# A change to a kernel

A Trainium2 kernel in raw Bass. Each change is traced through the code before it is run; then its result is given, and at the end why.

## The inputs

From the reference program:

~~~python
D_MODEL = 1024
BATCH = 1
SEQ = 1024
DEPTH = 1
N_META = 16
D_MIX = D_MODEL
EPS = 1e-6
N_ATTN_HEADS = 8
ATTN_HEAD_DIM = 64
D_ATTN = N_ATTN_HEADS * ATTN_HEAD_DIM
Q_RANK = 256
KV_RANK = 128
N_IDX_HEADS = 4
IDX_DIM = 64
TOPK_MAX = 256
Q_BLOCK = 128
N_REL_BUCKETS = 32
REL_MAX_DIST = 128
N_GDN_HEADS = 4
GDN_HEAD_DIM = 128
D_GDN = N_GDN_HEADS * GDN_HEAD_DIM
CONV_WIDTH = 4
CHUNK = 64
IN_PROJ_SPLITS = (Q_RANK, KV_RANK, IDX_DIM, N_IDX_HEADS, D_ATTN, D_GDN, D_GDN, D_GDN, D_GDN, N_GDN_HEADS, N_GDN_HEADS)
D_IN_PROJ = Q_RANK + KV_RANK + IDX_DIM + N_IDX_HEADS + D_ATTN + 4 * D_GDN + 2 * N_GDN_HEADS
kernel_name = "hybrid_dsa_gdn_parallel_heads"
_drawn_inputs = setup_inputs
def setup_inputs(seed: int = 0) -> dict:
    key = jax.random.key(seed)
    ks = jax.random.split(key, 20)
    nrm = jax.random.normal
    x = nrm(ks[0], (BATCH, SEQ, D_MODEL), jnp.float32)
    meta_tokens = nrm(ks[1], (N_META, D_MODEL), jnp.float32)
    rel_bias_table = 0.5 * nrm(ks[2], (N_REL_BUCKETS, N_ATTN_HEADS), jnp.float32)
    norm_gain = 1.0 + 0.02 * nrm(ks[3], (DEPTH, D_MODEL), jnp.float32)
    w_in = nrm(ks[4], (DEPTH, D_MODEL, D_IN_PROJ), jnp.float32) * D_MODEL ** -0.5
    cq_norm_gain = 1.0 + 0.02 * nrm(ks[5], (DEPTH, Q_RANK), jnp.float32)
    ckv_norm_gain = 1.0 + 0.02 * nrm(ks[6], (DEPTH, KV_RANK), jnp.float32)
    w_uq = nrm(ks[7], (DEPTH, Q_RANK, D_ATTN), jnp.float32) * Q_RANK ** -0.5
    w_ukv = nrm(ks[8], (DEPTH, KV_RANK, 2 * D_ATTN), jnp.float32) * KV_RANK ** -0.5
    w_q_idx = nrm(ks[9], (DEPTH, Q_RANK, N_IDX_HEADS * IDX_DIM), jnp.float32) * Q_RANK ** -0.5
    q_norm_gain = 1.0 + 0.02 * nrm(ks[10], (DEPTH, ATTN_HEAD_DIM), jnp.float32)
    k_norm_gain = 1.0 + 0.02 * nrm(ks[11], (DEPTH, ATTN_HEAD_DIM), jnp.float32)
    conv_w = nrm(ks[12], (DEPTH, CONV_WIDTH, 3 * D_GDN), jnp.float32) * CONV_WIDTH ** -0.5
    a_log = jnp.log(jax.random.uniform(ks[13], (DEPTH, N_GDN_HEADS), jnp.float32, minval=1.0, maxval=16.0))
    dt = jnp.exp(jax.random.uniform(ks[14], (DEPTH, N_GDN_HEADS), jnp.float32,
                                    minval=math.log(1e-3), maxval=math.log(1e-1)))
    dt_bias = dt + jnp.log(-jnp.expm1(-dt))
    gdn_norm_gain = 1.0 + 0.02 * nrm(ks[15], (DEPTH, GDN_HEAD_DIM), jnp.float32)
    w_out = nrm(ks[16], (DEPTH, D_MIX, D_MODEL), jnp.float32) * D_MIX ** -0.5
    return {"x": x, "meta_tokens": meta_tokens, "rel_bias_table": rel_bias_table, "norm_gain": norm_gain,
            "w_in": w_in, "cq_norm_gain": cq_norm_gain, "ckv_norm_gain": ckv_norm_gain, "w_uq": w_uq,
            "w_ukv": w_ukv, "w_q_idx": w_q_idx, "q_norm_gain": q_norm_gain, "k_norm_gain": k_norm_gain,
            "conv_w": conv_w, "a_log": a_log, "dt_bias": dt_bias, "gdn_norm_gain": gdn_norm_gain,
            "w_out": w_out}
def setup_inputs(seed=0):
    import zlib
    import numpy as np
    out = dict(_drawn_inputs(seed))
    spreads = {}
    factors = {'rel_bias_table': 3.254,
     'norm_gain': 4.288,
     'cq_norm_gain': 8.0,
     'ckv_norm_gain': 8.0,
     'q_norm_gain': 8.0,
     'k_norm_gain': 8.0,
     'gdn_norm_gain': 7.46}
    for name, (base, spread) in spreads.items():
        noise = np.random.default_rng([zlib.crc32(name.encode()), seed]).standard_normal(out[name].shape)
        drawn = base * np.exp(spread * noise) if base else spread * noise
        out[name] = __import__('jax').numpy.asarray(drawn.astype(out[name].dtype))
    for name, factor in factors.items():
        out[name] = (out[name] * factor).astype(out[name].dtype)
    return out
~~~

## The kernel

This version passes the check below. Parts that the changes do not touch are left out, as marked.

~~~python
import math
from contextlib import ExitStack
import concourse.bass as bass
import numpy as np
from concourse import mybir
F32 = mybir.dt.float32
BF16 = mybir.dt.bfloat16
I32 = mybir.dt.int32
ALU = mybir.AluOpType
ACT = mybir.ActivationFunctionType
AX = mybir.AxisListType
D, SEQ, META, EPS = 1024, 1024, 16, 1e-6
T = META + SEQ
HA, DA = 8, 64
HG, DG = 4, 128
HI = 4
TOPK = 256
CONV = 4
NB = SEQ // 128
NT = NB + 1
ROWS = [META] + [128] * NB
OFF = [0] + [META + 128 * i for i in range(NB)]
KEYS = [META + 128 * (i + 1) for i in range(NB)]
SC0 = [sum(KEYS[:i]) for i in range(NB + 1)]
KD = D // 128
NA = 460
CHUNKS = [(0, 272), (272, 656), (656, 1040)]
FILL = -1.0e30
LOWEST = -3.0e38
TOPBITS = 32
N_REL = 32
SKEW = 383
def rel_onehot():
    dist = np.arange(SKEW, dtype=np.int32)[::-1] - 127
    n = np.maximum(dist, 0)
    nf = np.maximum(n, 1).astype(np.float32)
    large = 16 + (np.log(nf / 16) / math.log(128 / 16) * 16).astype(np.int32)
    bucket = np.where(n < 16, n, np.minimum(large, 31))
    out = np.zeros((N_REL, SKEW), np.float32)
    out[bucket, np.arange(SKEW)] += 1.0
    out[N_REL - 1, :] -= 1.0
    return out
LEVELS = [2, 4, 8, 16, 32, 64]
PRE = ["nat", "rb", "kk"] + [f"{c}{l}" for l in LEVELS for c in "xy"] + ["w"]
def levels(t):
    return LEVELS[:3] if t == 0 else LEVELS
REC = [["0v"], ["0os"], ["0o0"], ["0yt", "1v"], ["0c"], ["1os", "0o1"], ["0o2"], ["0o3", "0fin"], ["1o0"], ["1yt"], ["1c"],
       ["1o1"], ["1o2"], ["1o3", "1fin"]]
def rec_stages(tiles):
    return [[(tiles[int(r[0])], r[1:]) for r in line
             if int(r[0]) < len(tiles) and (tiles[int(r[0])] or r[1:] in ("v", "os"))] for line in REC]
def stage_order():
    order, last = [], []
    for tiles in [(0, 1), (2, 3), (4, 5), (6, 7), (8,)]:
        for n, stage in enumerate(PRE):
            order += [(t, stage) for t in tiles if stage[0] not in "xy" or int(stage[1:]) in levels(t)]
            order += last[n] if n < len(last) else []
        last = rec_stages(tiles)
    return order + sum(last, [])
def pe_steps(t, stage):
    return {"nat": ["kn", "vn"], "os": ["o", "s"] if t else ["s"], "o0": [], "o1": [], "o2": [], "o3": ["out"],
            "fin": [], "c": []}.get(stage, [stage])
def dve_steps(t, stage):
    if stage[0] == "y" and stage != "yt":
        l = int(stage[1:])
        return ([f"tc{l}"] + ["tf16"] * (l == 16) + [f"ttc{l}"] if l <= 16 else ["tf32"] * (l == 32)) + [f"ttf{l}"]
    return {"nat": ["kbe", "kdec", "bv"], "rb": ["ga", "gq"],
            "kk": ["at", "aq", "t0", "t1", "t2", "t3", "tc1", "ttc1", "ttf1"], "v": ["vnew"],
            "os": ["s0", "s1", "s2", "s"] if t else ["s"], "yt": ["y0", "y1", "y2", "y"], "c": ["yt"],
            "fin": ["out"]}.get(stage, [])
def act_steps(t, stage):
    if stage[0] == "x":
        return [stage]
    return {"rb": [f"{g}{h}" for g in ("ga", "gq") for h in range(4)] + (["eq"] if t else []), "w": ["w"],
# ... lines 75 to 92 left out
def hybrid(nc, x, meta, rel, norm_gain, w_in, g_cq, g_ckv, w_uq, w_ukv, w_qi, g_qn, g_kn, conv_w, a_log,
           dt_bias, g_gdn, w_out, onehot, out):
    ctx = ExitStack()
    with ctx:
        def sb(name, shape, dt=F32):
            return ctx.enter_context(nc.sbuf_tensor(name, shape, dt))
        def sem(name):
            return ctx.enter_context(nc.semaphore(name))
        areaH = sb("areaH", [128, KD * T])
        areaW = sb("areaW", [128, 2 * KD * 512])
        areaC = sb("areaC", [128, 12 * (CONV - 1 + T)])
        areaQ = sb("areaQ", [128, 4 * SEQ + 4 * T + NT * 512])
        scores = sb("scores", [128, SC0[NB]])
        tmp = sb("tmp", [128, 2 * T])
        staging = sb("staging", [128, T])
        zst = staging[:, 0:1024].rearrange("p (s n) -> p s n", s=2)
        junk = sb("junk", [128, T], BF16)
        class Area:
            def __init__(self, ap):
                self.ap, self.at = ap, 0
            def take(self, *shape):
                n = int(np.prod(shape))
                v = self.ap[:, self.at:self.at + n]
                self.at += n
                assert self.at <= self.ap.shape[1], (self.at, self.ap.shape)
# ... lines 118 to 148 left out
        free = [ar[:, 512 * j:512 * j + 512] for ar in (areaQ[:, :], areaH[:, :], scores[:, :], tmp[:, :],
# ... lines 150 to 155 left out
        zG, ygdn, yT, yA, xres = a.take(2, 512), a.take(2, 512), a.take(4, 128), a.take(2, 4, 128), a.take(2, D)
        kdec, bv, TTf, wT, qd, aq = (blocks(4) for _ in range(6))
        kbe, AT, ATm0, ATm1, Tf, Xf = (blocks(2) for _ in range(6))
        ATm = [ATm0, ATm1]
        compact = [free.pop(0) for _ in range(2)]
        TTc, Tc, Xc = ([b[:, 128 * j:128 * j + 128].rearrange("p (h t) -> p h t", h=HG) for b in compact]
                       for j in range(3))
        vnew, S = blocks(2)
        a = Area(tmp)
        R = a.take(2, T)
        cum = tmp[:, 0:T]
        eqb = tmp[:, T:2 * T].bitcast(BF16)
        eq, drop = eqb[:, 0:T], eqb[:, T:2 * T]
        bias = tmp[:, 0:HA * 256].rearrange("p (h m) -> p h m", h=HA)
        a = Area(sb("scalars", [128, 560])[:, :])
        t1, t2 = a.take(NT, 8), a.take(NT, 8)
        lnb, gg, dec, tot = a.take(NT, 4), a.take(NT, 4), a.take(NT, 4), a.take(NT, 4)
        rv1, rv2, cb = a.take(NT, 4), a.take(NT, 4), a.take(NT, 4)
        skbe, skd, beta, cd = a.take(NT, 4), a.take(NT, 4), a.take(NT, 4), a.take(NT, 4)
        so, ro = a.take(4), a.take(4)
        small = sb("small", [128, 1500])
        s = Area(small)
        ident, triu, ones = s.take(128), s.take(128), s.take(128)
        maskS, maskI = s.take(128), s.take(128)
        ic, negc1 = s.take(32), s.take(32)
        gain = s.take(KD)
        gc = s.take(3)
        gq8, gk = s.take(1), s.take(1)
        epst = s.take(1)
        cw = s.take(CONV, 12)
        alog, dtb = s.take(HG), s.take(HG)
        ggd = s.take(128)
        ss, rx = s.take(NT), s.take(NT)
        st, rc = s.take(2, 2), s.take(2, 2)
        ssk, rk = s.take(2, 16), s.take(2, 16)
        widx = s.take(NT, 4)
        ba = s.take(NT, 8)
        cnt, need = s.take(8), s.take(8)
        mx, nm = s.take(HA * NB, 2), s.take(HA * NB)
        rs = s.take(HA * NB)
# ... lines 196 to 204 stand in the diff
        ps = ctx.enter_context(nc.psum_tensor("ps", [128, 8, 512], F32))
        pf = ps[:, :, :].rearrange("p b n -> p (b n)")
        skew_d = nc.dram_tensor("skew_scratch", [HA, 128 * SKEW], F32).ap()
        za_d = nc.dram_tensor("gate_a_scratch", [NB, 128, 4, 128], F32).ap()
        zg_d = nc.dram_tensor("gate_g_scratch", [SEQ, 512], F32).ap()
        oa_d = nc.dram_tensor("attn_scratch", [NB, 128, 512], F32).ap()
        s_gain, s_par, s_small, s_const, s_dconst = sem("gains_in"), sem("params_in"), sem("lat_weights_in"), sem("consts"), sem("dve_consts")
        s_w = [sem("w_in0"), sem("w_in1")]
        s_x = [sem("x_in0"), sem("x_in1")]
        s_rx, s_xn, s_xT, s_hn = sem("x_rstd"), sem("x_scaled"), sem("x_turned"), sem("hT_ready")
        s_al = sem("act_own")
        s_pA, s_rc, s_c1, s_cn, s_cT, s_ceD, s_ceA = (sem(n) for n in (
            "projA_done", "c_rstd", "c_copied", "c_scaled", "c_turned", "cT_ready", "kiT_ready"))
        s_kq, s_kqn, s_kqT, s_kTe, s_qTe, s_v = (sem(n) for n in (
# ... lines 219 to 225 stand in the diff
        s_ch, s_che, s_pad, s_tap, s_prod, s_cvP, s_cvD, s_cve = (sem(n) for n in (
            "chan_done", "chan_ready", "pads_zero", "conv_first_tap", "conv_products", "conv_sums_pool", "conv_sums_dve", "conv_ready"))
        s_S, s_red, s_far, s_nm, s_P, s_mbn, s_PT, s_PTe, s_o, s_on, s_ri, s_dg = (sem(n) for n in (
            "logits", "row_max", "row_max_far", "neg_max", "probs", "bias_mask", "probs_turned", "probsT_ready",
            "attn_out", "attn_gated", "sum_reciprocal", "sum_diagonal"))
        s_meta = sem("meta_logits_read")
        s_PTa = sem("probsT_ready_act")
        s_za, s_oo = [sem("za_in0"), sem("za_in1")], sem("attn_stored")
        s_sqk, s_ssq, s_gd, s_ga, s_gp = (sem(n) for n in (
            "k_squared", "sumsq_dots", "gates_dve", "gates_act", "gates_pe"))
        g_pe, g_dve, g_act, g_pool = sem("gdn_pe"), sem("gdn_dve"), sem("gdn_act"), sem("gdn_pool")
# ... lines 237 to 243 stand in the diff
            return ap.unsqueeze(2).broadcast_to([n, heads, width])
        def all_heads(ap, n, width=128, heads=HG):
            return ap.unsqueeze(1).broadcast_to([n, heads, width])
        def pieces(n):
            return [(j, min(j + 512, n)) for j in range(0, n, 512)]
        def split(i):
            return META if KEYS[i] > 1024 else 0
        def rounds(i):
            tiles = list(range(i + 2))
            return [tiles[j:j + 4] for j in range(0, len(tiles), 4)]
        def copy_round(copy, n, rr, tiles):
            src = ps[:, 6 + rr % 2, :].rearrange("p (k t) -> p k t", k=4)
            if tiles[0] == 0:
                copy(pT[0:META, n % 2, 0, :], src[0:META, 0, :])
                return copy(pT[:, n % 2, 1:len(tiles), :], src[:, 1:len(tiles), :])
            return copy(pT[:, n % 2, tiles[0]:tiles[-1] + 1, :], src[:, 0:len(tiles), :])
        ROUND0 = [0]
        for i in range(NB):
            for h in range(HA):
                ROUND0.append(ROUND0[-1] + len(rounds(i)))
        def turned(r):
            return ((s_PTe, r // 2 + 1) if r % 2 == 0 else (s_PTa, r // 2 + 1))
        zc = 452
        GROUPS = [None, zc, zc + 2048, zc + 512, zc + 1024, zc + 1536, None, None]
        WFREE = {2: (s_pA, NT), 3: (s_z, NB), 4: (s_z, 2 * NB), 5: (s_ch, 12), 6: (s_ch, 24), 7: (s_ch, 36)}
        CONV_POOL = 10
        def conv_sum(m):
            return (s_cvP, 6 * (m + 1)) if m < CONV_POOL else (s_cvD, 3 * (m + 1 - CONV_POOL))
        H2 = T // 2
        def half(k):
            lo = H2 * (k % 2)
            return staging[:, lo:lo + H2], conv[:, 11, 3 + lo:3 + lo + H2]
        GATES = [(2 * t, 2 * t + 1) for t in range(6)] + [(12,), (13,), (14,), (15,)]
        COPIES_FIRST = 4 * HA
        SQ0 = 3 * HA
        G_ABS, G_GG, G_DEC = 5, 8, 21
        G_SSQ, G_CB, G_ALL = 22, 27, 29
        ctx.enter_context(nc.allow_non_contiguous_dma(reason="gains and conv taps, a few KB, go one to a partition"))
        block = ctx.enter_context(nc.Block())
        @block.sync
        def _(sp):
# ... lines 285 to 333 left out
            sp.wait_ge(s_pen, NB)
# ... lines 335 to 367 left out
        def _(pool):
# ... lines 369 to 376 left out
                (alog, a_log[0].partition_broadcast(128)),
                (dtb, dt_bias[0].partition_broadcast(128)),
                (ggd, g_gdn[0].partition_broadcast(128)),
                (relt[:, :], rel),
            ] + [(cw[:, j, :], conv_w[0, j].rearrange("(m p) -> p m", p=128)) for j in range(CONV)]
            for dst, src in par[0:3]:
                pool.dma_start(dst, src).then_inc(s_gain, 16)
            done = [0]
            def link(ins):
                done[0] += 1
                ins.then_inc(s_const, 1)
                pool.wait_ge(s_const, done[0])
            link(nc.gpsimd.memset(ones, 1.0))
            sel = nc.gpsimd.affine_select
            link(nc.gpsimd.memset(ident, 0.0))
            link(sel(out=ident, in_=ident, compare_op=ALU.not_equal, fill=1.0, base=0, pattern=[[-1, 128]],
                     channel_multiplier=1))
            for dst, src in par[3:]:
                pool.dma_start(dst, src).then_inc(s_par, 16)
            link(sel(out=triu, in_=ones, compare_op=ALU.is_ge, fill=0.0, base=0, pattern=[[1, 128]],
                     channel_multiplier=-1))
            link(nc.gpsimd.memset(maskS, 0.0))
            link(sel(out=maskI, in_=maskS, compare_op=ALU.is_ge, fill=FILL, base=0, pattern=[[1, 128]],
                     channel_multiplier=-1))
            link(sel(out=maskS, in_=maskS, compare_op=ALU.is_gt, fill=FILL, base=0, pattern=[[1, 128]],
                     channel_multiplier=-1))
            for n, l in enumerate(LEVELS):
                m = masks[:, n, :].rearrange("p (b f) -> p b f", f=2 * l)
                link(sel(out=m, in_=ones.rearrange("p (b f) -> p b f", f=2 * l), compare_op=ALU.is_ge, fill=0.0,
                         base=0, pattern=[[-2 * l, 128 // (2 * l)], [0, 2 * l]], channel_multiplier=1))
                link(sel(out=m, in_=m, compare_op=ALU.is_ge, fill=0.0, base=l - 1,
                         pattern=[[2 * l, 128 // (2 * l)], [0, 2 * l]], channel_multiplier=-1))
            m = masks[:, 6, :].rearrange("p (b f) -> p b f", f=32)
            link(sel(out=m, in_=ones.rearrange("p (b f) -> p b f", f=32), compare_op=ALU.is_ge, fill=0.0, base=0,
                     pattern=[[-32, 4], [0, 32]], channel_multiplier=1))
            link(sel(out=m, in_=m, compare_op=ALU.is_ge, fill=0.0, base=31, pattern=[[32, 4], [0, 32]],
                     channel_multiplier=-1))
            link(nc.gpsimd.memset(ssq, 1.0))
            assert done[0] == N_CONST, done
            for i in range(1, NB):
                sc = scores[:, SC0[i + 1] - 128:SC0[i + 1]]
                pool.wait_ge(s_acc, HI * i)
                sel(out=sc, in_=sc, compare_op=ALU.is_ge, fill=LOWEST, base=0, pattern=[[-1, 128]],
                    channel_multiplier=1).then_inc(s_caus, 1)
            pool.wait_ge(s_che, 1)
            nc.gpsimd.memset(conv[:, :, 0:3], 0.0).then_inc(s_pad, 1)
            for m in range(CONV_POOL):
                pool.wait_ge(s_tap, m + 1)
                for k in range(2 * (CONV - 1)):
                    pool.wait_ge(s_prod, 6 * m + k + 1)
                    if k >= 2:
                        pool.wait_ge(s_cvP, 6 * m + k - 1)
                    sums, prod = half(k)
                    nc.gpsimd.tensor_tensor(sums, sums, prod, ALU.add).then_inc(s_cvP, 1)
            for i in range(NB):
                sc = scores[:, SC0[i + 1] - 128:SC0[i + 1]]
                pool.wait_ge(s_pen, i + 1)
                sel(out=sc, in_=sc, compare_op=ALU.is_ge, fill=FILL, base=0, pattern=[[-1, 128]],
                    channel_multiplier=1).then_inc(s_mb, 1)
            pool.wait_ge(s_mb, NB)
            pool.wait_ge(s_bias, 16 * HA)
            pool.wait_ge(s_ch, 36)
            for n in range(HA * NB):
                i, h = n // HA, n % HA
                near = 144 if i == 0 else 256
                if n >= 2:
                    pool.wait_ge(s_red, n - 1)
                nc.gpsimd.tensor_tensor(mbn[:, n % 2, 0:near], scores[:, SC0[i + 1] - near:SC0[i + 1]],
                                        bias[:, h, 256 - near:256], ALU.add).then_inc(s_mbn, 1)
                t = (n - SQ0) // 3
                if n >= SQ0 and (n - SQ0) % 3 == 0 and t < NT:
                    if t == 0:
                        pool.wait_ge(s_cve, 12)
                    else:
                        pool.wait_ge(s_ssq, t)
                    v = conv[:, 0:8, 3 + OFF[t]:3 + OFF[t] + ROWS[t]]
                    o = sqk.rearrange("p (m t) -> p m t", m=8)[:, :, 0:ROWS[t]]
                    nc.gpsimd.tensor_tensor(o, v, v, ALU.mult).then_inc(s_sqk, 1)
            pool.wait_ge(s_on, NB)
            pool.wait_ge(s_oo, 16 * NB)
            def mask(t, k):
                l = levels(t)[k]
                nc.gpsimd.tensor_tensor(ATm[k % 2][t % 2], AT[t % 2], all_heads(masks[:, LEVELS.index(l), :], 128),
                                        ALU.mult).then_inc(g_pool, 1)
            for t, stage in ORDER:
                if stage == "rb" and t:
                    pool.wait_ge(g_act, AC(t, "eq"))
                    q = qd[t % 4]
                    nc.gpsimd.tensor_tensor(q, q, conv[:, 0:4, 3 + OFF[t]:3 + OFF[t] + 128],
                                            ALU.mult).then_inc(g_pool, 1)
                if stage == "kk":
                    pool.wait_ge(g_dve, DV(t, "at"))
# ... lines 469 to 477 left out
                if stage == "w" and t:
# ... lines 479 to 481 left out
                    nc.gpsimd.tensor_tensor(z4, z4, all_heads(ggd, 128), ALU.mult).then_inc(g_pool, 1)
        @block.scalar
        def _(act):
# ... lines 485 to 491 left out
            act.wait_ge(s_dconst, N_DCONST)
            def x_rstd(t):
                n = ROWS[t]
                act.wait_ge(s_x[t % 2], 16 * (t // 2 + 1))
                link(A(junk[0:n, 0:D], xin[0:n, t % 2, :], ACT.Square, accum_out=ss[0:n, t:t + 1]))
                link(A(rx[0:n, t:t + 1], ss[0:n, t:t + 1], ACT.Ln, scale=1.0 / D, bias=epst[0:n]))
                A(rx[0:n, t:t + 1], rx[0:n, t:t + 1], ACT.Exp, scale=-0.5).then_inc(s_rx, 1)
            def latents(t):
# ... lines 500 to 504 left out
                A(junk[0:n, 0:256], ps[0:n, b, 0:256], ACT.Square, scale=1 / 16,
                  accum_out=st[0:n, t % 2, 0:1])
                link(A(junk[0:n, 256:384], ps[0:n, b, 256:384], ACT.Square, scale=128 ** -0.5,
                       accum_out=st[0:n, t % 2, 1:2]))
# ... lines 509 to 534 left out
            for n in range(HI * (NB - 1)):
# ... lines 536 to 539 left out
                A(R[:, n % 2, 0:KEYS[i]], pf[:, 1536 * (n % 2):1536 * (n % 2) + KEYS[i]], ACT.Relu).then_inc(s_relu, 1)
# ... lines 541 to 545 left out
            def norm_kq(t):
                n = ROWS[t]
                act.wait_ge(s_kq, t + 1)
                for h in range(16):
                    ins = A(sq2[0:n, 64 * h:64 * h + 64], pf[0:n, 64 * h:64 * h + 64], ACT.Square, scale=1 / 8,
                            accum_out=ssk[0:n, t % 2, h:h + 1])
# ... lines 552 to 607 left out
            def probabilities(n):
                nk = KEYS[n // HA]
                act.wait_ge(s_nm, n + 1)
                A(L[:, n % 3, 0:nk], L[:, n % 3, 0:nk], ACT.Exp, bias=nm[:, n:n + 1],
                  accum_out=rs[:, n:n + 1]).then_inc(s_P, 1)
# ... lines 613 to 641 left out
            for t, stage in ORDER:
                n, s_, r_ = ROWS[t], t % 2, t % 4
                if stage == "rb":
                    for name, buf in (("ga", AT[s_]), ("gq", aq[r_])):
                        act.wait_ge(g_dve, DV(t, name))
                        for h in range(HG):
                            A(buf[0:n, h, 0:n], buf[0:n, h, 0:n], ACT.Exp, bias=cb[0:n, t, h:h + 1]).then_inc(g_act, 1)
                    if t:
                        if t >= 5:
                            act.wait_ge(g_pe, PE(t - 4, "o"))
                        A(qd[r_], heads(2 * s_ + 1), ACT.Exp).then_inc(g_act, 1)
                if stage[0] == "x":
                    act.wait_ge(g_pe, PE(t, stage))
                    if int(stage[1:]) <= 16:
                        nc.scalar.copy(Xc[s_], ps[:, 2 * s_, 0:128].rearrange("p (h t) -> p h t", h=HG)).then_inc(g_act, 1)
                    else:
                        nc.scalar.copy(Xf[s_], heads(2 * s_)).then_inc(g_act, 1)
                if stage == "w":
                    act.wait_ge(g_pe, PE(t, "w"))
                    if t >= 5:
                        act.wait_ge(g_pe, PE(t - 4, "v"))
                    nc.scalar.copy(wT[r_][:, :, 0:n], heads(2 * s_)[:, :, 0:n]).then_inc(g_act, 1)
                if stage == "os" and t:
                    act.wait_ge(g_pe, PE(t, "o"))
                    if t > 1:
                        act.wait_ge(g_dve, DV(t - 1, "y"))
                    for h in range(HG):
                        A(junk[:, 128 * h:128 * h + 128], ps[:, 5, 128 * h:128 * h + 128], ACT.Square,
                          scale=DG ** -0.5, accum_out=so[:, h:h + 1]).then_inc(g_act, 1)
                    act.wait_ge(g_act, AC(t, "so3"))
                    A(ro, so, ACT.Ln, bias=epst).then_inc(g_act, 1)
                    act.wait_ge(g_act, AC(t, "ln"))
                    A(ro, ro, ACT.Exp, scale=-0.5).then_inc(g_act, 1)
        @block.vector
        def _(dve):
            V = nc.vector
            d = [0]
            def dlink(ins):
                d[0] += 1
                ins.then_inc(s_dconst, 1)
                dve.wait_ge(s_dconst, d[0])
# ... lines 683 to 690 stand in the diff
                V.tensor_scalar(xin[0:n, t % 2, :], xin[0:n, t % 2, :], rx[0:n, t:t + 1], None, ALU.mult).then_inc(s_xn, 1)
            def h_turned(t):
                n = ROWS[t]
                for b in range(2):
                    dve.wait_ge(s_xT, 2 * t + b + 1)
                    bank = ps[:, 2 * (t % 2) + b, :].rearrange("p (k t) -> p k t", k=4)[:, :, 0:n]
                    V.tensor_tensor(hT[:, 4 * b:4 * b + 4, tok(t)], bank, per_head(gain[:, 4 * b:4 * b + 4], 128, n, 4),
                                    ALU.mult).then_inc(s_hn, 1)
            def scale_c(t):
                n, b = ROWS[t], 4 + t % 2
                dve.wait_ge(s_rc, t + 1)
                if t >= 2:
                    dve.wait_ge(s_cT, t - 1)
                V.tensor_scalar(cn[0:n, t % 2, 0:256], ps[0:n, b, 0:256], rc[0:n, t % 2, 0:1], None, ALU.mult)
                V.tensor_scalar(cn[0:n, t % 2, 256:384], ps[0:n, b, 256:384], rc[0:n, t % 2, 1:2], None,
                                ALU.mult).then_inc(s_cn, 1)
            def c_turned(t):
                n = ROWS[t]
                dve.wait_ge(s_cT, t + 1)
                dve.wait_ge(s_ceA, t + 1)
                src = ps[:, 6 + t % 2, 0:384].rearrange("p (k t) -> p k t", k=3)[:, :, 0:n]
                V.tensor_tensor(cT[:, :, tok(t)], src, per_head(gc, 128, n, 3), ALU.mult).then_inc(s_ceD, 1)
            for t in range(NT + 3):
                if t < NT:
                    scale_x(t)
                if t == 1:
                    dve.wait_ge(s_gain, 48)
                if 1 <= t <= NT:
                    h_turned(t - 1)
                if 2 <= t < NT + 2:
                    scale_c(t - 2)
                if t >= 3:
                    c_turned(t - 3)
            dve.wait_ge(s_par, N_PAR)
            V.tensor_scalar(gq8, gq8, DA ** -0.5, None, ALU.mult).then_inc(s_tl, 1)
            dve.wait_ge(s_tl, 1)
            g = [0]
            def glink(ins):
                g[0] += 1
                ins.then_inc(s_gd, 1)
                dve.wait_ge(s_gd, g[0])
            dve.wait_ge(s_c1, NT)
            glink(V.tensor_tensor(t2[:, :, 4:8], ba[:, :, 4:8], all_heads(dtb, 128, 4, NT), ALU.add))
            glink(V.tensor_scalar(t2[:, :, 0:4], ba[:, :, 0:4], -1.0, None, ALU.mult))
            glink(V.tensor_scalar(t1, t2, -1.0, None, ALU.mult))
            glink(V.tensor_tensor(t1, t1, t2, ALU.max))
            glink(V.tensor_scalar(t2, t2, 0.0, None, ALU.max))
            assert g[0] == G_ABS
            dve.wait_ge(s_ga, 3)
            glink(V.tensor_tensor(t1, t1, t2, ALU.add))
            glink(V.tensor_scalar(lnb, t1[:, :, 0:4], -1.0, None, ALU.mult))
            glink(V.scalar_tensor_tensor(gg, t1[:, :, 4:8], -1.0, all_heads(alog, 128, 4, NT), ALU.mult, ALU.mult))
            assert g[0] == G_GG
            dve.wait_ge(s_const, N_CONST)
            glink(V.memset(ic, 0.0))
            for b in range(4):
                rows = slice(32 * b, 32 * b + 32)
                glink(V.tensor_copy(ic[rows], ident[rows, 32 * b:32 * b + 32]))
            for n, l in enumerate(LEVELS):
                m = masks[:, n, :].rearrange("p (b c f) -> p b c f", c=2, f=l)
                glink(V.memset(m[:, :, 0, :], 0.0))
            glink(V.memset(negc1, 0.0))
            V.tensor_scalar(negc1.rearrange("p (b c) -> p b c", c=2)[:, :, 1],
                            ic.rearrange("p (b c) -> p b c", c=2)[:, :, 0], -1.0, None, ALU.mult)
            dve.wait_ge(s_gp, 1)
            p1 = ps[:, 5, 0:8 * NT].rearrange("p (c t h) -> p c t h", c=2, h=4)
            V.tensor_copy(dec, p1[:, 0])
            glink(V.tensor_copy(tot, p1[:, 1]))
            assert g[0] == G_DEC, g
            for n in range(HI * (NB - 1)):
                i, h = 1 + n // HI, n % HI
                sc = scores[:, SC0[i]:SC0[i] + KEYS[i]]
                dve.wait_ge(s_relu, n + 1)
                if h == 0:
                    V.tensor_scalar(sc, R[:, n % 2, 0:KEYS[i]], widx[:, i + 1, h:h + 1], None,
                                    ALU.mult).then_inc(s_acc, 1)
                else:
                    dve.wait_ge(s_acc, n)
                    V.scalar_tensor_tensor(sc, R[:, n % 2, 0:KEYS[i]], widx[:, i + 1, h:h + 1], sc, ALU.mult,
# ... lines 770 to 828 stand in the diff
                if j > 1:
                    dve.wait_ge(s_cvD, 3 * (m - CONV_POOL) + j - 1)
                V.scalar_tensor_tensor(staging[:, :], conv[:, m, j:j + T], cw[:, j, m:m + 1], staging[:, :],
                                       ALU.mult, ALU.add).then_inc(s_cvD, 1)
            for m in range(CONV_POOL, 11):
                for j in range(1, CONV):
                    conv_tap(m, j)
            dve.wait_ge(s_ch, 36)
            dve.wait_ge(s_mb, NB)
            def logits(n):
                i, h = n // HA, n % HA
                near = 144 if i == 0 else 256
                far = KEYS[i] - near
                lg = pf[:, 1536 * (n % 2):1536 * (n % 2) + KEYS[i]]
                dve.wait_ge(s_S, n + 1)
                if n >= 3:
                    dve.wait_ge(s_PT, ROUND0[n - 2])
                first, lo0 = LOWEST, split(i)
                if lo0:
                    V.tensor_tensor_reduce(L[:, n % 3, 0:lo0], ps[:, 2, 0:lo0], scores[:, SC0[i]:SC0[i] + lo0],
                                           1.0, first, ALU.add, ALU.max, mx[:, n, 1:2]).then_inc(s_meta, 1)
                    dve.wait_ge(s_meta, h + 1)
                    first = mx[:, n, 1:2]
                if far:
                    V.tensor_tensor_reduce(L[:, n % 3, lo0:far], lg[:, 0:far - lo0],
                                           scores[:, SC0[i] + lo0:SC0[i] + far],
                                           1.0, first, ALU.add, ALU.max, mx[:, n, 0:1]).then_inc(s_far, 1)
                    dve.wait_ge(s_far, n + 1 - HA)
                    first = mx[:, n, 0:1]
                dve.wait_ge(s_mbn, n + 1)
                V.tensor_tensor_reduce(L[:, n % 3, far:KEYS[i]], lg[:, far - lo0:KEYS[i] - lo0], mbn[:, n % 2, 0:near],
                                       1.0, first, ALU.add, ALU.max, mx[:, n, 1:2]).then_inc(s_red, 1)
                dve.wait_ge(s_red, n + 1)
                V.tensor_scalar(nm[:, n:n + 1], mx[:, n, 1:2], -1.0, None, ALU.mult).then_inc(s_nm, 1)
            def copy_even_rounds(n):
                for r, tiles in enumerate(rounds(n // HA)):
                    rr = ROUND0[n] + r
                    if rr % 2 == 0:
                        dve.wait_ge(s_PT, rr + 1)
                        if n >= 2:
                            dve.wait_ge(s_o, n - 1)
                        copy_round(V.tensor_copy, n, rr, tiles).then_inc(s_PTe, 1)
            def gate_block(i):
# ... lines 872 to 877 left out
                V.tensor_tensor(oA, ps[:, 5, :], zA[:, i % 2, :], ALU.mult).then_inc(s_on, 1)
            def sums(n):
# ... lines 880 to 884 left out
                V.tensor_scalar(diag[:, n % 2, :], ident, rinv[:, n % 2:n % 2 + 1], None, ALU.mult).then_inc(s_dg, 1)
            for m in range(HA * NB + 3):
# ... lines 887 to 903 left out
                if m == SQ0 + 3 * NT + 4:
                    dve.wait_ge(s_ga, 4)
                    glink(V.scalar_tensor_tensor(rv1, ssq[:, :, 4:8], -0.5, dec, ALU.mult, ALU.add))
                    glink(V.tensor_tensor(rv1, rv1, lnb, ALU.add))
                    V.scalar_tensor_tensor(rv2, ssq[:, :, 0:4], -0.5, dec, ALU.mult, ALU.add)
                    glink(V.scalar_tensor_tensor(cb, ssq[:, :, 4:8], -0.5, dec, ALU.mult, ALU.subtract))
                    glink(V.tensor_scalar(rv2, rv2, -0.5 * math.log(DG), None, ALU.add))
                    glink(V.tensor_tensor(t2[:, :, 0:4], cb, tot, ALU.add))
                    assert g[0] == G_CB, g
                if m == SQ0 + 3 * NT + 8:
                    dve.wait_ge(s_ga, 8)
                    glink(V.tensor_scalar(skbe, skbe, -1.0, None, ALU.mult))
# ... lines 916 to 922 left out
            def spread(dst, src):
                return V.tensor_tensor(dst.rearrange("p h (b t) -> p h b t", b=4),
                                       src.unsqueeze(2).broadcast_to([128, HG, 4, 32]), bd32, ALU.mult)
            def norm_keys(t):
# ... lines 927 to 930 left out
                V.tensor_tensor(kbe[s_][0:n], bank(2 * s_)[0:n], per_head(skbe[0:n, t], n), ALU.mult).then_inc(g_dve, 1)
                V.tensor_tensor(kdec[r_][0:n], bank(2 * s_)[0:n], per_head(skd[0:n, t], n), ALU.mult).then_inc(g_dve, 1)
                dve.wait_ge(g_pe, PE(t, "vn"))
                V.tensor_tensor(bv[r_][0:n], bank(2 * s_ + 1)[0:n], per_head(beta[0:n, t], n), ALU.mult).then_inc(g_dve, 1)
            def exponents(t):
# ... lines 936 to 939 left out
                V.tensor_tensor(AT[s_][0:n, :, 0:n], bank(2 * s_)[0:n, :, 0:n], all_heads(maskS[0:n, 0:n], n, n),
                                ALU.add).then_inc(g_dve, 1)
                V.tensor_tensor(aq[r_][0:n, :, 0:n], bank(2 * s_ + 1)[0:n, :, 0:n], all_heads(maskI[0:n, 0:n], n, n),
                                ALU.add).then_inc(g_dve, 1)
            def products(t):
                n, s_, r_ = ROWS[t], t % 2, t % 4
                kk = pf[0:n, 1024 * s_:1024 * s_ + 1024].rearrange("p (h g t) -> p h g t", h=HG, g=2)
                at, q = AT[s_], aq[r_]
                dve.wait_ge(g_pe, PE(t, "kk"))
                dve.wait_ge(g_act, AC(t, "gq3"))
                V.tensor_tensor(at[0:n, :, 0:n], kk[:, :, 1, 0:n], at[0:n, :, 0:n], ALU.mult).then_inc(g_dve, 1)
                V.tensor_tensor(q[0:n, :, 0:n], kk[:, :, 0, 0:n], q[0:n, :, 0:n], ALU.mult).then_inc(g_dve, 1)
                dve.wait_ge(g_dve, DV(t, "at"))
                for b in range(4):
                    rows = slice(32 * b, 32 * b + 32)
                    V.tensor_tensor(TTc[s_][rows], at[rows, :, 32 * b:32 * b + 32], all_heads(negc1[rows], 32, 32),
                                    ALU.mult).then_inc(g_dve, 1)
                dve.wait_ge(g_dve, DV(t, "t3"))
                V.tensor_tensor(TTc[s_], TTc[s_], all_heads(ic, 128, 32), ALU.add).then_inc(g_dve, 1)
# ... lines 959 to 961 left out
            def merge(t, l):
                s_, r_ = t % 2, t % 4
                dve.wait_ge(g_pe, PE(t, f"y{l}"))
                if l <= 16:
                    V.tensor_tensor(Tc[s_], Tc[s_], ps[:, 2 * s_ + 1, 0:128].rearrange("p (h t) -> p h t", h=HG),
                                    ALU.subtract).then_inc(g_dve, 1)
# ... lines 968 to 973 left out
                else:
                    if l == 32:
                        V.tensor_tensor(Tf[s_], Tf[s_], bank(2 * s_ + 1), ALU.subtract).then_inc(g_dve, 1)
                    b = 2 * s_ if l == 32 else 2 * s_ + 1
                    V.tensor_tensor(TTf[r_], TTf[r_], bank(b), ALU.subtract).then_inc(g_dve, 1)
            def state(t):
# ... lines 980 to 983 left out
                for h in range(HG):
                    V.scalar_tensor_tensor(S[:, h, :], S[:, h, :], cd[:, t, h:h + 1], bank(4)[:, h, :], ALU.mult,
                                           ALU.add).then_inc(g_dve, 1)
            def gate_tile(t):
# ... lines 988 to 992 left out
                for h in range(HG):
                    V.scalar_tensor_tensor(ygdn[:, u % 2, 128 * h:128 * h + 128], bank(5)[:, h, :],
                                           ro[:, h:h + 1], zG[:, u % 2, 128 * h:128 * h + 128], ALU.mult,
                                           ALU.mult).then_inc(g_dve, 1)
            for t, stage in ORDER:
# ... lines 998 to 1016 left out
                elif stage == "fin":
                    dve.wait_ge(g_pe, PE(t, "out"))
                    dve.wait_ge(s_xr[u % 2], 16 * (u // 2 + 1))
                    V.tensor_tensor(xres[:, u % 2, :], pf[:, 3072:4096], xres[:, u % 2, :], ALU.add).then_inc(g_dve, 1)
        @block.tensor
        def _(pe):
# ... lines 1023 to 1065 left out
            pe.wait_ge(s_const, N_CONST)
# ... lines 1067 to 1083 left out
            for n in range(HI * (NB - 1)):
# ... lines 1085 to 1088 left out
                for lo, hi in pieces(KEYS[i]):
# ... lines 1090 to 1093 left out
            pe.wait_ge(s_par, N_PAR)
# ... lines 1095 to 1155 left out
            def dots(n):
# ... lines 1157 to 1163 left out
                for lo, hi in pieces(KEYS[i] - lo0):
# ... lines 1165 to 1212 left out
            for t, stage in ORDER:
# ... lines 1214 to 1230 left out
                elif stage == "kk":
                    pe.wait_ge(g_dve, DV(t, "gq"))
                    if t:
                        pe.wait_ge(g_act, AC(t, "eq"))
# ... lines 1235 to 1332 left out
~~~

## The check

Each version is built for the chip and then run in the instruction-level simulator with its race detector on. The run must end, and the outputs must be finite and agree with the reference within bounds. A version can fail by a data race, a semaphore race, a deadlock, NaN or inf, wrong values, a read of memory that it has not written, or a refusal by the build. The simulator fills memory that was never written with NaN and refuses most reads of bytes that still belong to an earlier tile.

## Change 1, to the kernel above

~~~diff
--- before.py
+++ after.py
@@ -196,9 +196,7 @@
         rinv = s.take(2)
         ssq = s.take(NT, 8)
         masks = sb("masks", [128, 7, 128], BF16)
-        iw = sb("iw", [128, 6, 8], I32)
-        bits, cand, flip, pat, hit = (iw[:, j, :] for j in range(5))
-        patf = pat.bitcast(F32)
+        iw = sb("iw", [128, 5, 8], I32)
         relt = sb("relt", [N_REL, HA])
         oneh = zst[:, 0, 0:SKEW]
         rowst = areaC[:, 1024:3072].rearrange("p (s m) -> p s m", s=4)[:, :, 0:SKEW]
@@ -219,7 +217,7 @@
             "kq_done", "kq_scaled", "kq_turned", "kT_ready", "qT_ready", "v_ready"))
         s_qi, s_qie, s_iq, s_relu, s_acc, s_caus = (sem(n) for n in (
             "qi_done", "qiT_ready", "index_dots", "index_relu", "index_scores", "scores_causal"))
-        s_tk, s_tl, s_pen, s_mb = sem("topk_steps"), sem("topk_own"), sem("penalty"), sem("penalty_causal")
+        s_tl, s_pen, s_mb = sem("topk_own"), sem("penalty"), sem("penalty_causal")
         s_rb, s_rbe, s_oneh, s_bias = (sem(n) for n in ("bias_rows", "bias_rows_out", "onehot_in", "bias_in"))
         s_sk = [sem(f"skew_written{i}") for i in range(4)]
         s_z, s_ze, s_zo = sem("z_done"), sem("z_ready"), [sem("z_out0"), sem("z_out1")]
@@ -237,7 +235,7 @@
         s_zg, s_yc, s_xr, s_out = ([sem(f"{n}{i}") for i in range(2)] for n in ("zg_in", "oa_in", "xres_in", "y_out"))
         ORDER = stage_order()
         PE, DV, AC, PO = (Steps(ORDER, f) for f in (pe_steps, dve_steps, act_steps, pool_steps))
-        N_CONST, N_DCONST, N_PAR = 22, 5, 16 * 12
+        N_CONST, N_DCONST, N_PAR = 22, 3, 16 * 12
         def tok(t):
             return slice(OFF[t], OFF[t] + ROWS[t])
         def per_head(ap, n, width=128, heads=HG):
@@ -683,8 +681,6 @@
             dlink(V.memset(epst, EPS))
             dlink(V.memset(ba, 0.0))
             dlink(V.memset(junk[:, :], 0.0))
-            dlink(V.memset(bits, 0))
-            dlink(V.memset(cand, 0))
             def scale_x(t):
                 n = ROWS[t]
                 dve.wait_ge(s_rx, t + 1)
@@ -770,59 +766,48 @@
                                            ALU.add).then_inc(s_acc, 1)
             NI = NB - 1
             dve.wait_ge(s_caus, NI)
-            base = 1
-            U, B = iw[:, 5, 0:NI], bits[:, 0:NI]
-            V.memset(U, 0).then_inc(s_tl, 1)
-            V.memset(B, -2 ** 31).then_inc(s_tl, 1)
-            dve.wait_ge(s_tl, base + 2)
-            PER = 6 + NI
-            with dve.Fori(0, TOPBITS) as it:
-                cd_, fl, pt, ht = (v[:, 0:NI] for v in (cand, flip, pat, hit))
-                V.tensor_tensor(cd_, U, B, ALU.bitwise_or).then_inc(s_tk, 1)
-                dve.wait_ge(s_tk, it * PER + 1)
-                V.tensor_scalar(fl, cd_, 31, -1, ALU.arith_shift_right, ALU.bitwise_xor).then_inc(s_tk, 1)
-                dve.wait_ge(s_tk, it * PER + 2)
-                V.scalar_tensor_tensor(pt, fl, -2 ** 31, cd_, ALU.bitwise_or, ALU.bitwise_xor).then_inc(s_tk, 1)
-                dve.wait_ge(s_tk, it * PER + 3)
+            cd_, candf, thr = iw[:, 0, 0:NI], iw[:, 0, 0:NI].bitcast(F32), iw[:, 1, 0:NI].bitcast(F32)
+            sgn, ofs, negc = (iw[:, j, 0:NI].bitcast(F32) for j in (2, 3, 4))
+            step = ps[:, 5, 0:NI].bitcast(I32)
+            done = [1]
+            def tlink(ins):
+                done[0] += 1
+                ins.then_inc(s_tl, 1)
+                dve.wait_ge(s_tl, done[0])
+            def count(i, at, op, init):
+                n = KEYS[i]
+                tlink(V.tensor_scalar(junk[:, 0:n], scores[:, SC0[i]:SC0[i] + n], at, init, op, ALU.add,
+                                      accum_out=cnt[:, i - 1:i]))
+            for i in range(1, NB):
+                tlink(V.memset(negc[:, i - 1:i], float(KEYS[i] + 1 - 2 * TOPK)))
+                count(i, 0.0, ALU.is_ge, 0.0)
+            tlink(V.tensor_scalar(sgn, cnt[:, 0:NI], float(TOPK), 1.0, ALU.is_ge, ALU.subtract))
+            tlink(V.tensor_tensor(ofs, sgn, negc, ALU.mult))
+            tlink(V.tensor_scalar(sgn, sgn, 2.0, 1.0, ALU.mult, ALU.add))
+            for i in range(1, NB):
+                sc = scores[:, SC0[i]:SC0[i] + KEYS[i]]
+                tlink(V.tensor_scalar(sc, sc, sgn[:, i - 1:i], None, ALU.mult))
+            tlink(V.memset(cd_, 1 << (TOPBITS - 2)))
+            for bit in reversed(range(TOPBITS - 1)):
                 for i in range(1, NB):
-                    V.tensor_scalar(junk[:, 0:KEYS[i]], scores[:, SC0[i]:SC0[i] + KEYS[i]],
-                                    patf[:, i - 1:i], 0.0, ALU.is_ge, ALU.add,
-                                    accum_out=cnt[:, i - 1:i]).then_inc(s_tk, 1)
-                    dve.wait_ge(s_tk, it * PER + 3 + i)
-                V.tensor_scalar(ht, cnt[:, 0:NI], float(TOPK), -1.0, ALU.is_ge, ALU.mult).then_inc(s_tk, 1)
-                V.tensor_scalar(B, B, 1, None, ALU.logical_shift_right)
-                dve.wait_ge(s_tk, it * PER + 4 + NI)
-                V.tensor_tensor(ht, ht, cd_, ALU.bitwise_and).then_inc(s_tk, 1)
-                dve.wait_ge(s_tk, it * PER + 5 + NI)
-                V.tensor_tensor(U, U, ht, ALU.bitwise_or).then_inc(s_tk, 1)
-                dve.wait_ge(s_tk, it * PER + 6 + NI)
-            V.tensor_scalar(flip[:, 0:NI], U, 31, -1, ALU.arith_shift_right, ALU.bitwise_xor).then_inc(s_tl, 1)
-            dve.wait_ge(s_tl, base + 3)
-            V.scalar_tensor_tensor(pat[:, 0:NI], flip[:, 0:NI], -2 ** 31, U, ALU.bitwise_or,
-                                   ALU.bitwise_xor).then_inc(s_tl, 1)
-            dve.wait_ge(s_tl, base + 4)
+                    count(i, candf[:, i - 1:i], ALU.is_ge, ofs[:, i - 1:i])
+                tlink(V.tensor_scalar(step, cnt[:, 0:NI], float(TOPK), float(1 << bit), ALU.is_lt, ALU.mult))
+                nxt = (1 << bit) >> 1
+                tlink(V.scalar_tensor_tensor(cd_, step, nxt, cd_, ALU.bitwise_or, ALU.bitwise_xor))
+            tlink(V.tensor_tensor(thr, candf, sgn, ALU.mult))
             for i in range(1, NB):
-                V.tensor_scalar(junk[:, 0:KEYS[i]], scores[:, SC0[i]:SC0[i] + KEYS[i]], patf[:, i - 1:i], 0.0,
-                                ALU.is_gt, ALU.add, accum_out=cnt[:, i - 1:i]).then_inc(s_tl, 1)
-                dve.wait_ge(s_tl, base + 4 + i)
-            base += NI - 1
-            V.tensor_scalar(need[:, 0:NI], cnt[:, 0:NI], -1.0, float(TOPK), ALU.mult, ALU.add).then_inc(s_tl, 1)
+                sc = scores[:, SC0[i]:SC0[i] + KEYS[i]]
+                tlink(V.tensor_scalar(sc, sc, sgn[:, i - 1:i], None, ALU.mult))
+                count(i, thr[:, i - 1:i], ALU.is_gt, 0.0)
+            tlink(V.tensor_scalar(need[:, 0:NI], cnt[:, 0:NI], -1.0, float(TOPK), ALU.mult, ALU.add))
             V.memset(scores[:, 0:KEYS[0]], 0.0).then_inc(s_pen, 1)
-            dve.wait_ge(s_tl, base + 6)
-            k = base + 6
             for i in range(1, NB):
-                sc, thr, nk = scores[:, SC0[i]:SC0[i] + KEYS[i]], patf[:, i - 1:i], KEYS[i]
-                V.tensor_scalar(eq[:, 0:nk], sc, thr, None, ALU.is_equal).then_inc(s_tl, 1)
-                dve.wait_ge(s_tl, k + 1)
-                V.tensor_tensor_scan(cum[:, 0:nk], eq[:, 0:nk], junk[:, 0:nk], 0.0, ALU.add,
-                                     ALU.bypass).then_inc(s_tl, 1)
-                dve.wait_ge(s_tl, k + 2)
-                V.scalar_tensor_tensor(drop[:, 0:nk], cum[:, 0:nk], need[:, i - 1:i], eq[:, 0:nk], ALU.is_gt,
-                                       ALU.mult).then_inc(s_tl, 1)
-                dve.wait_ge(s_tl, k + 3)
-                V.scalar_tensor_tensor(sc, sc, thr, drop[:, 0:nk], ALU.is_ge, ALU.subtract).then_inc(s_tl, 1)
-                dve.wait_ge(s_tl, k + 4)
-                k += 4
+                sc, at, nk = scores[:, SC0[i]:SC0[i] + KEYS[i]], thr[:, i - 1:i], KEYS[i]
+                tlink(V.tensor_scalar(eq[:, 0:nk], sc, at, None, ALU.is_equal))
+                tlink(V.tensor_tensor_scan(cum[:, 0:nk], eq[:, 0:nk], junk[:, 0:nk], 0.0, ALU.add, ALU.bypass))
+                tlink(V.scalar_tensor_tensor(drop[:, 0:nk], cum[:, 0:nk], need[:, i - 1:i], eq[:, 0:nk], ALU.is_gt,
+                                             ALU.mult))
+                tlink(V.scalar_tensor_tensor(sc, sc, at, drop[:, 0:nk], ALU.is_ge, ALU.subtract))
                 V.tensor_scalar(sc, sc, -1.0, -FILL, ALU.add, ALU.mult).then_inc(s_pen, 1)
             def conv_tap(m, j):
                 dve.wait_ge(s_tap, m + 1)
~~~

### Trace

1. The diff, hunk by hunk.
 - `iw` shrinks from [128, 6, 8] to [128, 5, 8] I32. The names `bits, cand, flip, pat, hit, patf` go.
 - Semaphore `s_tk` goes.
 - `N_DCONST` goes from 5 to 3.
 - The two memsets of `bits` and `cand` go.
 - The `Fori` search becomes an unrolled search over `iw` rows 0 to 4 and a PSUM word `step` in bank 5. It negates `scores` in place and later restores them, and counts with a pointer `init`. Every step counts on `s_tl` through `tlink`.
 - The tie-breaking loop keeps its operations, under `tlink`.

2. Constants. After the hunk the `dlink` calls are `epst`, `ba` and `junk`, so `s_dconst` ends at 3. ACT's `act.wait_ge(s_dconst, N_DCONST)` waits for 3, which is reachable and final.

3. `s_tl` values. The earlier `gq8` scaling increments it to 1, and `done = [1]` starts from there. Each `tlink` adds 1 and then waits for exactly that value.
 - First trip: `memset(negc[:, 0:1])` gives 2, and the first `count` gives 3. The pair loop ends at 1+14 = 15.
 - `sgn`, `ofs` and `sgn` give 18, seven negations give 25, and the `cd_` memset gives 26.
 - The 31 bits take 7+2 each, 279 in all, giving 305. `thr` gives 306, the restoring loop 320, `need` 321, and four per block over seven blocks gives 349.
 - All increments come from the vector queue, each followed by its wait. No printed line shows another engine incrementing `s_tl`. The old code also took `s_tl` past 1, so a `wait_ge` of 1 elsewhere is unaffected.

4. Same-engine hazards. The Trainium skill's VectorE page says the pipeline drain does not make a same-engine read-after-write safe. Here each producer (`cnt`, `step`, `cd_`, `sgn`, `ofs`, `thr`) is followed by a completion wait before its reader. The penalty write `tensor_scalar(sc, sc, -1.0, ...)` follows the wait on the preceding `scalar_tensor_tensor`. The memset of `scores[:, 0:KEYS[0]]`, which is not under `tlink`, touches block 0, which the search never reads.

5. Initialised bytes. NI is 7, and every view is 0:7 of a row.
 - `negc` columns 0 to 6 are memset one by one before `ofs` reads them.
 - `cnt` is written by the seven counts before `sgn`, and `cd_` is memset before `candf` is read.
 - `step` is written in the trip that reads it. `thr` comes from a full write.
 - `junk` was last written by the counts of the restoring loop, the last of them over all 1040 columns, with comparison results, so the scan's bypassed second operand is finite.
 - Column 7 of `iw` is never read.

6. Does the bit search settle? `cd_` starts at 1<<30.
 - At bit 30, a failing count gives `step` = 1<<30; `(step | 1<<29) ^ cd_` clears bit 30 and sets bit 29. A passing count gives step 0, and only bit 29 is set.
 - A middle trip, bit 15, does the same with 1<<14.
 - At bit 0 `nxt` is 0, so only a clearing can happen.
 
 Values up to 2^30 are single bits, exact in fp32 and in the conversion to int32. The result is the largest nonnegative pattern whose adjusted count is at least 256. Pattern 0x7F800000 would have to be met by infinite scores, and `LOWEST` negated is 3.0e38, so it is cleared. No NaN candidate follows.

7. The negative branch. `sgn` is first (cnt >= 256) - 1, so 0 or -1. `ofs` is 0 or 511 - KEYS, then `sgn` becomes 1 or -1.
 - For i=1, KEYS is 272 and `ofs` is 239. The 256th largest score is the 17th largest negated one, and count + 239 >= 256 means count >= 17.
 - For i=7, KEYS is 1040 and `ofs` is -529. The needed count is 785, which is 1040-256+1.
 
 The offset is right if it enters the sum once. Zero scores become -0.0 and fail `is_ge` against a positive candidate, as they should. Where 256 or more are nonnegative the candidate may reach 0, and the ties at zero go through `eq`.

8. Does `init` enter once or per element? The call is `tensor_scalar(junk, scores, at, init, op, ALU.add, accum_out=...)`. The old call passed 0.0 there, which does not tell the two readings apart. The Trainium skill does not say how the second scalar joins the accumulator output. Adding once is the reading under which the formula of step 7 balances. Per-element addition would spoil almost every row of block 1, since causal fills make its nonnegative count small. This stays the main unproved point.

9. Operand legality. Both pointer scalars of `count` are fp32 views, so they share a dtype as the engine needs. `step` is a 4-byte PSUM write, and its reader takes only one tensor from PSUM, which the Trainium skill's PSUM page allows. The immediates `nxt` are powers of two or zero in a bitwise instruction, of the same kind as the previous -2**31.

10. Bank 5.
 - Earlier users: `p1` is copied under `glink` before the index loop. Odd index rounds with KEYS 1040 fill columns 2560 to 2575 of `pf`, the first 16 of bank 5. ACT's Relu reads them, and the vector loop waited for `s_relu` = 28.
 - A later user: `gate_block` needs probability work. Block 0's `s_pen` and the following `s_mb` come only after the search, and `logits` products feed from `dots` under lines left out.
 - Between: key, z and channel projections may run on TensorE meanwhile. Key normalisation is seen in columns 0 to 1023, banks 0 and 1. The banks of the z and channel products are in lines left out, and no printed line puts one in bank 5.

11. Scores sign. Pool's second `sel` on scores waits `s_pen` >= i+1, after restoration and penalty. Multiplying by -1 twice is exact, and `thr` = `candf` * `sgn` matches the restored sign. `need` then uses `is_gt` counts with init 0.0.

12. Weighing. Counts, waits, initial writes and search arithmetic close. The riskiest accesses are the pointer `init` with `accum_out`, where a per-element reading would give wrong values, and `step` in bank 5, where an unseen projection could collide. The printed lines show no failure. `tlink` orders every new access on the vector side, and the `s_relu` waits close the last visible user of the bank. The forecast is a pass, with a moderate remaining doubt.

Verdict before the run: it passes the check (chance of passing: 66 in 100).

### Result

The version produced NaN or inf.

~~~text
NonfiniteError: iw has 111 nonfinite elements, 86.71875%
~~~

## Why change 1 failed

Another version passed the same check. Against the failing version:

~~~diff
--- before.py
+++ after.py
@@ -27,6 +27,7 @@
 CHUNKS = [(0, 272), (272, 656), (656, 1040)]
 FILL = -1.0e30
 LOWEST = -3.0e38
+MASKED = -1.5e38
 TOPBITS = 32
 N_REL = 32
 SKEW = 383
@@ -414,7 +415,7 @@
             for i in range(1, NB):
                 sc = scores[:, SC0[i + 1] - 128:SC0[i + 1]]
                 pool.wait_ge(s_acc, HI * i)
-                sel(out=sc, in_=sc, compare_op=ALU.is_ge, fill=LOWEST, base=0, pattern=[[-1, 128]],
+                sel(out=sc, in_=sc, compare_op=ALU.is_ge, fill=MASKED, base=0, pattern=[[-1, 128]],
                     channel_multiplier=1).then_inc(s_caus, 1)
             pool.wait_ge(s_che, 1)
             nc.gpsimd.memset(conv[:, :, 0:3], 0.0).then_inc(s_pad, 1)
~~~

The rule comes from the message: the checker refuses a nonfinite value in `iw`. 86.71875% of 128 is 111, one [128, 1] column, likely the `candf[:, i-1:i]` scalar; the message names no instruction.

In block 1 row p has 127-p masked keys, filled with `LOWEST` = -3.0e38. Rows 0 to 110 see at most 255 keys, so they are negative and their fills become +3.0e38. With `ofs` 239 the test passes at 17 such keys: 127-p >= 17 gives p <= 110, which is 111 rows. For them every candidate up to 0x7F000000 (2^127, about 1.70e38) passes, as 3.0e38 is larger. Then `nxt` sets bit 23, giving 0x7F800000, which is inf.

The old search met these rows through 0xFF7FFFFF, finite, and kept that bit; the fill did no harm.

`MASKED = -1.5e38` in the `sel` removes it: 1.5e38 < 2^127, so bit 24 is cleared before bit 23 is tried and the exponent never fills. That cures it.

On a chip, a compare with inf would likely be false, the bit be cleared and the search go on to 3.0e38, so likely only the checker objects (not run; no skill page settles it).

The trace in hindsight. Step 6 went wrong. It wrote "Pattern 0x7F800000 would have to be met by infinite scores, and `LOWEST` negated is 3.0e38, so it is cleared." That shows only that the candidate is rejected after being tried; to be tried it must first be the operand `at` of a `count`. Its sentence "No NaN candidate follows" therefore did not answer whether inf occurs. The trips run by hand were bits 30, 15 and 0. Bits 24 and 23 were not run, though the printed `LOWEST = -3.0e38` exceeds 2^127 in magnitude, and the printed `sel` with the offset of step 7 gives exactly 111 rows. Step 12's "search arithmetic close" and "The printed lines show no failure" carry the same error on.

Step 8 left the `init` reading open. The count of 111 needs the offset to enter once, as does the passing version, which keeps that call. The bank 5 doubt of step 10 is likewise about lines the passing version keeps. The semaphore sums of step 3 recount correctly.

To carry over. When a threshold search builds float bit patterns, run the trips at the exponent's last bits against the largest fill value, because a candidate with all exponent bits set is an operand even if the count then rejects it.
